# A change to a kernel

A Trainium2 kernel in Tile. Each change is traced through the code before it is run; then its result is given, and at the end why.

## The inputs

From the reference program:

~~~python
D_MODEL = 1024
BATCH = 1
SEQ = 256
DEPTH = 1
DEC_BATCH = 1
DEC_SEQ = 1024
PAST_LEN = 128
N_GROUPS = 4
D_POOL = D_MODEL
D_CONV = D_MODEL
D_FNET = D_MODEL
G_POOL = D_POOL // N_GROUPS
G_FNET = D_FNET // N_GROUPS
POOL_WINDOWS = (2, 4, 8, 16)
CONV_WIDTH = 31
CONV_PAD = CONV_WIDTH // 2
D_FF = 4 * D_MODEL
D_PLE = 256
N_BRANCH = 3
D_IN = D_POOL + 2 * D_CONV + D_FNET + N_BRANCH * D_MODEL
SPLITS = (D_POOL, D_POOL + 2 * D_CONV, D_POOL + 2 * D_CONV + D_FNET)
EPS = 1e-6
kernel_name = "hybrid_pool_conv_fourier_encoder"
_first_inputs = setup_inputs
_narrow_inputs = setup_inputs
~~~

The reference program's inputs, by name, type and shape:

~~~text
x_prompt: float32 [1, 256, 1024]
x_sample: float32 [1, 1024, 1024]
p_prompt: float32 [1, 1, 256, 256]
p_sample: float32 [1, 1, 1024, 256]
norm_mix_g: float32 [1, 1024]
w_in: float32 [1, 1024, 7168]
b_gate: float32 [1, 3072]
pool_w: float32 [1, 4, 256, 256]
pool_scale: float32 [1, 1024]
conv_w: float32 [1, 31, 1024]
conv_b: float32 [1, 1024]
conv_ln_g: float32 [1, 1024]
conv_ln_b: float32 [1, 1024]
conv_out_w: float32 [1, 1024, 1024]
fnet_w: float32 [1, 4, 256, 256]
w_o: float32 [1, 1024, 1024]
norm_ff_g: float32 [1, 1024]
w_ff1: float32 [1, 1024, 4096]
w_ff2: float32 [1, 4096, 1024]
norm_ple_g: float32 [1, 1024]
w_ple_gate: float32 [1, 1024, 1024]
w_ple_proj: float32 [1, 256, 1024]
final_norm_g: float32 [1024]
~~~

## The kernel

This version passes the check below. Parts that the changes do not touch are left out, as marked.

~~~python
from collections import deque
import numpy as np
import concourse.bass as bass
import concourse.tile as tile
from concourse import mybir
F32 = mybir.dt.float32
F32R = mybir.dt.float32r
AF = mybir.ActivationFunctionType
ALU = mybir.AluOpType
P = 128
KT = 8
S = 1024
R = 256
T = S + R
SLOT = 1288
WIDE = 1328
GAP = 15
TAPS = 31
CW = S + GAP + R
NB = ((0, 512), (512, 512), (1024, 256))
EW, OW = 642, 638
EPS = 1e-6
V_GMIX, V_GFF, V_GPLE, V_GFIN, V_BG, V_PS, V_CB, V_LG, V_LB, V_CWT = 0, 8, 16, 24, 32, 56, 64, 72, 80, 88
NV = V_CWT + KT * TAPS
NEDGE = 4 * 40
NCONST = NV + P + 10 + 1 + 4 + NEDGE
class Weights:
    def __init__(self, nc, pool, units):
        self.nc, self.pool, self.units = nc, pool, units
        self.raw, self.split = {}, {}
        self.loaded = self.prepared = self.at = 0
    def load(self, upto, parts=1):
        todo = []
        while self.loaded < min(upto, len(self.units)):
            i = self.loaded
            if self.units[i][1] is not None:
                self.raw[i] = self.pool.tile([P, 1024], F32, tag="wr", bufs=2, name=f"wr{i}")
# ... lines 38 to 46 left out
    def load_into(self, tiles):
        for t in tiles:
            self.nc.sync.dma_start(out=t[:, :1024], in_=self.units[self.loaded][1])
            self.raw[self.loaded] = t[:, :1024]
            self.loaded += 1
    def prepare_parts(self, parts):
        raw = self.raw.pop(self.prepared)
        hi, lo = self.operands()
        for c in range(0, 1024, 1024 // parts):
            cols = slice(c, c + 1024 // parts)
            self.nc.vector.tensor_copy(out=hi[:, cols], in_=raw[:, cols])
            self.nc.vector.tensor_tensor(out=lo[:, cols], in0=raw[:, cols], in1=hi[:, cols].bitcast(F32),
                                         op=ALU.subtract)
            yield
    def operands(self):
        i = self.prepared
        self.prepared += 1
        self.split[i] = tuple(self.pool.tile([P, 1024], F32R, tag=t, bufs=3, name=f"{t}{i}") for t in ("wh", "wl"))
        return self.split[i]
    def prepare(self, upto):
        nc = self.nc
        while self.prepared < min(upto, len(self.units)):
            i = self.prepared
            self.load(i + 1)
            raw = self.raw.pop(i)
            eng = self.units[i][0]
            hi, lo = self.operands()
            if eng in "dq":
                nc.vector.tensor_copy(out=hi, in_=raw)
            else:
                nc.scalar.activation(out=hi, in_=raw, func=AF.Copy)
            (nc.gpsimd if eng in "pq" else nc.vector).tensor_tensor(
                out=lo, in0=raw, in1=hi[:, :].bitcast(F32), op=ALU.subtract)
    def next(self, ahead=2, loads=3):
        i = self.at
        self.at += 1
        self.prepare(i + 1 + ahead)
        self.load(i + loads + ahead)
        return self.split.pop(i)
def trunk_tile(tc, nc, a):
    from contextlib import ExitStack
    with ExitStack() as ctx:
        _trunk(ctx, tc, nc, a)
def _trunk(ctx, tc, nc, a):
    cp = ctx.enter_context(tc.tile_pool(name="const", bufs=1))
    wp = ctx.enter_context(tc.tile_pool(name="wts", bufs=2))
    bp = ctx.enter_context(tc.tile_pool(name="big", bufs=1))
    dp = ctx.enter_context(tc.tile_pool(name="spill", bufs=1, space=bass.MemoryType.DRAM))
    pm = ctx.enter_context(tc.tile_pool(name="pm", bufs=2, space=bass.MemoryType.PSUM))
    pq = ctx.enter_context(tc.tile_pool(name="pq", bufs=2, space=bass.MemoryType.PSUM))
    ctx.enter_context(tc.manual_schedule(engines={mybir.EngineType.SP}))
    dve, act, pe, pool, sp = nc.vector, nc.scalar, nc.tensor, nc.gpsimd, nc.sync
    BUFS = dict(R=16, F=8, v=2, c=2, q=2, s=3)
    count = [0]
    def slot(tag, dt=F32, name="x"):
        count[0] += 1
        cols = WIDE if tag in "vc" else SLOT
        return bp.tile([P, cols], dt, tag=tag, bufs=BUFS[tag], name=f"{name}{count[0]}")
    def spill(cols, name):
        count[0] += 1
        return dp.tile([P, cols], F32, tag=f"{name}{count[0]}", name=f"d_{name}{count[0]}")
    def mm_psum():
        count[0] += 1
        return pm.tile([P, 1536], F32, tag="mm", name=f"mm{count[0]}")
    def sm_psum():
        count[0] += 1
        return pq.tile([P, 512], F32, tag="sm", name=f"sm{count[0]}")
    def f32(ap):
        return ap.bitcast(F32)
    cst = cp.tile([P, NCONST], F32, name="cst")
# ... lines 117 to 126 left out
    mean_col = cp.tile([P, 1], F32, name="mean_col")
    dve.memset(mean_col, 1.0 / 1024.0)
    def vec(base, i):
        return cst[:, base + i:base + i + 1]
    bg = deque()
    def pump(budget):
        while bg and budget > 0:
            try:
                budget -= next(bg[0])
            except StopIteration:
                bg.popleft()
    def drain():
        pump(1e9)
    def passes(ps, w, x, wc, xo, blocks, first, last, between=None):
        (wh, wl), (xh, xl) = w, x
        for n, (ww, xx) in enumerate(((wh, xh), (wh, xl), (wl, xh))):
            for po, xb, size in blocks:
                ins = pe.matmul(ps[:, po:po + size], ww[:, wc:wc + P], xx[:, xo + xb:xo + xb + size],
                                start=first and n == 0, stop=last and n == 2)
                if between:
                    next(between, None)
        return ins
    TB = tuple((b, b, n) for b, n in NB)
    def mtile(ps, w, xs, wcs, blocks=TB, xo=0, first=True, last=True):
        for j, (x, wc) in enumerate(zip(xs, wcs)):
            passes(ps, w, x, wc, xo, blocks, first and j == 0, last and j == len(xs) - 1)
    def split(src, tag, name, cols=T, lo_tag=None, eng=dve):
        hi = slot(tag, dt=F32R, name=name + "h")
        lo = slot(lo_tag or tag, dt=F32R, name=name + "l")
        act.activation(out=hi[:, :cols], in_=src[:, :cols], func=AF.Copy)
        eng.tensor_tensor(out=lo[:, :cols], in0=src[:, :cols], in1=f32(hi[:, :cols]), op=ALU.subtract)
        return hi, lo
    def token_rsqrt(ss, lo=0, hi=T):
        n = (hi - lo) // P
        pc = sm_psum()
        for _ in token_sums(pc, ss, lo, hi):
            pass
        return rsqrt_of(pc, n)
    def token_sums(pc, ss, lo=0, hi=T):
        for j in range((hi - lo) // P):
            pe.matmul(pc[:, j:j + 1], ss[:, lo + j * P:lo + (j + 1) * P], ones_col, start=True, stop=True)
            yield
    def rsqrt_of(pc, n):
        count[0] += 1
        c = cp.tile([P, 10], F32, tag="cmp", bufs=2, name=f"cmp{count[0]}")
        r = cp.tile([P, 10], F32, tag="cmr", bufs=2, name=f"cmr{count[0]}")
        dve.tensor_scalar(out=c[:, :n], in0=pc[:, :n], scalar1=1.0 / 1024.0, scalar2=EPS,
                          op0=ALU.mult, op1=ALU.add)
        pool.tensor_tensor(out=r[:, :n], in0=c[:, :n], in1=mhalf[:, :n], op=ALU.pow)
        return r
    def token_rows(r, dst, lo=0, hi=T, by_dma=True):
        n = (hi - lo) // P
        if by_dma:
# ... lines 180 to 182 left out
            rt = cp.tile([10, P], F32, tag="cmt", bufs=1, name=f"cmt{count[0]}")
            act.activation(out=rt[:n, :], in_=ps[:n, :P], func=AF.Copy)
            d = dp.tile([1, T], F32, tag=f"rt{count[0]}", name=f"d_rt{count[0]}")
# ... lines 186 to 195 left out
    def token_stat(ss, dst, by_dma=True):
        token_rows(token_rsqrt(ss), dst, by_dma=by_dma)
    def stat_steps(ss, dst, k0, k1):
        r = []
        return {k0: lambda: r.append(token_rsqrt(ss)), k1: lambda: token_rows(r[0], dst)}
# ... lines 201 to 222 left out
    def row_tile(name):
        count[0] += 1
        return cp.tile([P, T], F32, tag="rb", bufs=1, name=f"{name}_{count[0]}")
    W = Weights(nc, wp, units)
    K8 = [k * P for k in range(KT)]
    def pool_raw(b, tag):
        t = slot(tag, name="wpr")
        sp.dma_start(out=t[:, :1024], in_=a["w_pool"][b])
        return t
    PARTS = (slice(0, 512), slice(512, T)), (slice(0, T),)
# ... lines 233 to 243 left out
    F = []
    for k in range(KT):
        t = slot("F", name="xT")
        sp.dma_start(out=t[:, :T], in_=a["xT"][k])
# ... lines 248 to 253 left out
    ph, mw_t, mw_d, X = [], [], [], []
    ss = slot("c", name="ss")
    def square(k):
        if k == 0:
            act.activation(out=ss[:, :T], in_=F[k][:, :T], func=AF.Square)
        else:
            sq = slot("v", name="sq")
            if k == 1:
                pool.tensor_tensor(out=sq[:, :T], in0=F[k][:, :T], in1=F[k][:, :T], op=ALU.mult)
            else:
                act.activation(out=sq[:, :T], in_=F[k][:, :T], func=AF.Square)
            dve.tensor_tensor(out=ss[:, :T], in0=ss[:, :T], in1=sq[:, :T], op=ALU.add)
    def proj(ps, w, i, k, between=None):
        passes(ps, w, ph[k], k * 512 + (i % 4) * P, 0, TB, k == 0, k == 1, between)
    prj = {}
    def proj_out(i, ps):
        st = slot("R" if i < 5 else "s", name="prj")
        act.activation(out=st[:, :T], in_=ps[:, :T], func=AF.Copy)
        prj[i] = st
    def proj_spill(i):
        sp.dma_start(out=proj_d[:, i * T:(i + 1) * T], in_=prj.pop(i)[:, :T])
# ... lines 275 to 287 left out
    def channel_map_out(g, pm_, ps_):
        t = slot("cv"[g % 2], dt=F32R, name="mw")
        for src, h, l, n in ((pm_[:, :512], t[:, :512], t[:, 512:1024], 512),
                             (ps_[:4], mid[0][:4, g * 256:(g + 1) * 256], mid[1][:4, g * 256:(g + 1) * 256], 256)):
            act.activation(out=h, in_=src, func=AF.Copy)
            dve.tensor_tensor(out=l, in0=src, in1=f32(h), op=ALU.subtract)
        mw_t.append(t)
    def xn_scale(k):
        dve.scalar_tensor_tensor(out=F[k][:, :T], in0=F[k][:, :T], scalar=vec(V_GMIX, k), in1=rb,
                                 op0=ALU.mult, op1=ALU.mult)
    def pool_slots():
        return slot("R", dt=F32R, name="wph"), slot("R", dt=F32R, name="wpl")
    def pool_split(raw, hi, lo):
        dve.tensor_copy(out=hi[:, :1024], in_=raw[:, :1024])
        dve.tensor_tensor(out=lo[:, :1024], in0=raw[:, :1024], in1=f32(hi[:, :1024]), op=ALU.subtract)
    first_u = []
    def fold_step(g, h, eng=act):
        w, m = W.next(0, 1), wp[g // 2]
        ps = mm_psum()
        b = (g % 2) * 512
# ... lines 308 to 325 left out
        out = st[:, :1024].rearrange("p (n k j) -> p n k j", n=2, k=4)
        if eng is dve:
            dve.tensor_copy(out=out, in_=src)
        else:
# ... lines 330 to 332 left out
    def map_step(g, w):
        return g, *channel_map(g, w, sm_psum(), sm_psum()[:, :256])
    xnh = []
    def xn_hi(k):
        hi = slot("R", dt=F32R, name="xnh")
        xnh.append(hi)
        return act.activation(out=hi[:, :T], in_=F[k][:, :T], func=AF.Copy)
    def xn_lo(k, eng=dve):
        lo = slot("R", dt=F32R, name="xnl")
        ins = eng.tensor_tensor(out=lo[:, :T], in0=F[k][:, :T], in1=f32(xnh[k][:, :T]), op=ALU.subtract)
        X.append((xnh[k], lo))
        return ins
    E = mybir.EngineType
    with tc.manual_schedule(engines={E.PE, E.DVE, E.Activation, E.Pool}):
        steps = W.prepare_parts(2)
        for k in range(2):
            hi, lo = slot("R", dt=F32R, name="ph"), slot("R", dt=F32R, name="pl")
            next(steps)
            for cols in PARTS[k]:
                act.activation(out=hi[:, cols], in_=pt[k][:, cols], func=AF.Copy)
                dve.tensor_tensor(out=lo[:, cols], in0=pt[k][:, cols], in1=f32(hi[:, cols]), op=ALU.subtract)
            ph.append((hi, lo))
        for _ in steps:
            pass
        ct = slot("R", dt=F32R, name="ct")
        raws = [slot("R", name="wr") for _ in range(2)]
        wp = [pool_slots(), None]
        W.prepare(2)
        w = W.next(0, 1)
        pss = [mm_psum(), mm_psum()]
        for k, blocks, inner in ((0, TB[:1], 1), (0, TB[1:], 1), (1, TB, 0)):
# ... lines 364 to 376 left out
        square(2)
        pool.dma_start(out=ct[:, :1156], in_=a["dft"][4][:, :1156])
        proj_out(1, pss[1])
        square(3)
        W.load_into(raws)
        def proj_tile(i):
            ps = mm_psum()
            proj(ps, w, i, 0)
            proj(ps, w, i, 1)
            return ps
# ... lines 387 to 389 left out
        proj_out(3, proj_tile(3))
        w = W.next(0, 0)
        ps = proj_tile(4)
        square(6)
# ... lines 394 to 420 left out
        mid = [slot("q", dt=F32R, name="mid") for _ in range(2)]
        wf = W.next(0, 1)
        channel_map_out(*map_step(0, wf))
        fold_step(0, 0)
# ... lines 425 to 432 left out
        xn_scale(0)
        wf = W.next(0, 1)
        channel_map_out(*map_step(2, wf))
        xn_hi(0)
# ... lines 437 to 465 left out
        xn_scale(6)
        xn_lo(5, pool)
        xn_hi(6)
        xn_lo(6)
# ... lines 470 to 472 left out
        for t in mw_t:
            mw_d.append(spill(1024, "mw"))
            sp.dma_start(out=mw_d[-1], in_=f32(t[:, :1024]))
        wu = [W.next(0, 3), W.next(0, 3)]
        pss_u = [mm_psum(), mm_psum()]
        for k in range(10):
            for n in range(2):
                j = k - 2 * n
                if 0 <= j < KT:
                    passes(pss_u[n], wu[n], X[j], K8[j], 0, TB, j == 0, j == KT - 1)
    msp_d = dp.tile([16, 1024], F32, tag="msp", name="d_msp")
    for n, t in enumerate((mid[0], mid[1], mid[0], mid[0])):
# ... lines 485 to 509 left out
        bufs = [slot("c", name="w1"), slot("c", name="w2")]
# ... lines 511 to 530 left out
    def pair(xs, blocks=TB, between=()):
        between = dict(between)
        ws = [W.next(), W.next(1)]
        pss = [mm_psum(), mm_psum()]
        for k in range(len(xs) + 2):
# ... lines 536 to 544 left out
    def single():
        w = W.next()
        ps = mm_psum()
        for j in range(KT):
            ins = passes(ps, w, X[j], K8[j], 0, TB, j == 0, j == KT - 1)
            if j in inside:
                with tc.issue_after(ins.ins):
                    inside.pop(j)()
        return ps
    def up_evac(i, ps):
        u = slot("v", name="up")
        for c0, c1 in ((0, 8), (1032, 1040), (1296, 1304)):
            pool.memset(u[:, c0:c1], 0.0)
        act.activation(out=u[:, 8:1032], in_=ps[:, :S], func=AF.Copy)
        act.activation(out=u[:, 1040:1296], in_=ps[:, S:T], func=AF.Copy)
        return u
    gate_d = []
    def gate(i):
        ps = single()
        st = slot("s", name="gt")
        act.activation(out=st[:, :T], in_=ps[:, :T], func=AF.Sigmoid, bias=vec(V_BG, i))
        d = spill(T, "gate")
        act.dma_start(out=d, in_=st[:, :T])
        gate_d.append(d)
    Z = []
    def zsplit(k):
        Z.append(split(F[k], "svcqFFFF"[k], "z", lo_tag="svcqFFFs"[k]))
        yield 1.4
    def fold_weights(g):
        p, m = slot("s", name="wf"), slot("s", name="wf")
        act.dma_start(out=p[:, :1024], in_=w_in[16 + 2 * g])
        act.dma_start(out=m[:, :1024], in_=w_in[17 + 2 * g])
        t = row_tile("wf")
        dve.tensor_tensor(out=t[:, :1024], in0=p[:, :1024], in1=m[:, :1024], op=ALU.add)
        yield 1.14
        dve.tensor_tensor(out=m[:, :1024], in0=p[:, :1024], in1=m[:, :1024], op=ALU.subtract)
        act.dma_start(out=folded[g], in_=t[:, :1024])
        act.dma_start(out=folded[4 + g], in_=m[:, :1024])
        yield 1.14
    fold_q = [fold(k) for k in range(KT)]
    for i, ps in enumerate(pss_u):
        bg.append(pooled(7 - i, up_evac(i, ps)))
# ... lines 587 to 589 left out
    for i in range(2, 8):
# ... lines 591 to 596 left out
        with tc.issue_after(last[0].ins), tc.issue_after(last[1].ins):
            pump(13)
    bg.extend(zsplit(k) for k in range(KT - 1))
    for i in range(2):
        gate(i)
        pump(13)
    bg.append(zsplit(KT - 1))
    drain()
    EB = ((0, 0, 322), (512, 322, 320))
    OB = ((0, 0, 320), (512, 320, 318))
    u_d = {}
    def u_evac(key, ps, blocks, cols):
# ... lines 609 to 613 left out
        if key == ("e", "sp"):
            d = dp.tile([16, EW], F32, tag="usp", name="d_usp")
# ... lines 616 to 621 left out
    for g in range(4):
        w = W.next()
        ps = mm_psum()
        mtile(ps, w, Z, K8, EB)
        u_evac(("e", g), ps, EB, EW)
    wh, wl = W.next()
    dve.tensor_copy(out=wh.rearrange("p (k j) -> p k j", k=KT)[:, :, 4:8],
                    in_=f32(wl.rearrange("p (k j) -> p k j", k=KT)[:, :, 0:4]))
    ps = mm_psum()
    for k in range(KT):
        for n in range(2):
            for po, xb, size in EB:
                pe.matmul(ps[:, po:po + size], wh[:, K8[k]:K8[k] + P], Z[k][n][:, xb:xb + size],
                          start=k == 0 and n == 0, stop=k == KT - 1 and n == 1)
    u_evac(("e", "sp"), ps, EB, EW)
    for g in range(4):
        w = W.next()
        ps = mm_psum()
        mtile(ps, w, Z, K8, OB, xo=EW)
        u_evac(("o", g), ps, OB, OW)
    C = [None] * 8
# ... lines 643 to 649 left out
        dve.tensor_scalar(out=acc[1][:, :CW], in0=v[:, 1:1 + CW], scalar1=wt(1), scalar2=None, op0=ALU.mult)
        yield .9
        for tap in range(2, TAPS):
            d = acc[tap % 2]
            dve.scalar_tensor_tensor(out=d[:, :CW], in0=v[:, tap:tap + CW], scalar=wt(tap), in1=d[:, :CW],
                                     op0=ALU.mult, op1=ALU.add)
            yield 1.48
        c = slot("F", name="vc")
        C[i] = c
        for o0, n, s0 in ((0, S, 0), (S, R, S + GAP)):
            dve.tensor_tensor(out=c[:, o0:o0 + n], in0=acc[0][:, s0:s0 + n], in1=acc[1][:, s0:s0 + n], op=ALU.add)
        yield 1.4
        if i == 0:
            t = slot("q", name="lsum")
            lsum.append(t)
            act.activation(out=t[:, :T], in_=c[:, :T], func=AF.Copy)
        else:
            t = lsum[0]
            dve.tensor_tensor(out=t[:, :T], in0=t[:, :T], in1=c[:, :T], op=ALU.add)
        yield 1.4
    SW, waiting, free = [], deque(), []
    def swish_splits():
        while free and waiting:
            SW.append(split(C[waiting.popleft()], "R", "sw"))
            yield 1.4
    def layernorm():
        t = lsum[0]
        mu = slot("v", name="mu")
        def mean():
            for b, n in NB:
                ps = sm_psum()
                pe.matmul(ps[:, :n], mean_col.to_broadcast([P, P]), t[:, b:b + n], start=True, stop=True)
                act.activation(out=mu[:, b:b + n], in_=ps[:, :n], func=AF.Copy)
        inside[6] = mean
        yield 1e9
        ss = slot("v", name="lss")
        for i in range(8):
            c = C[i]
            dve.tensor_tensor(out=c[:, :T], in0=c[:, :T], in1=mu[:, :T], op=ALU.subtract)
            yield 1.4
            if i == 0:
                act.activation(out=ss[:, :T], in_=c[:, :T], func=AF.Square)
            else:
                sq = slot("c", name="lsq")
                act.activation(out=sq[:, :T], in_=c[:, :T], func=AF.Square)
                dve.tensor_tensor(out=ss[:, :T], in0=ss[:, :T], in1=sq[:, :T], op=ALU.add)
                yield 1.4
        rb = row_tile("rb")
        inside.update(stat_steps(ss, rb, 2, 6))
        yield 1e9
        yield 1e9
        for i in range(8):
            c = C[i]
            dve.tensor_tensor(out=c[:, :T], in0=c[:, :T], in1=rb, op=ALU.mult)
            yield 1.4
            sg = slot("c", name="sw")
            act.activation(out=c[:, :T], in_=c[:, :T], func=AF.Identity, scale=vec(V_LG, i), bias=vec(V_LB, i))
            act.activation(out=sg[:, :T], in_=c[:, :T], func=AF.Sigmoid)
            dve.tensor_tensor(out=c[:, :T], in0=c[:, :T], in1=sg[:, :T], op=ALU.mult)
            yield 1.4
            waiting.append(i)
            yield from swish_splits()
    for i in range(8):
        pg = single()
        sg = slot("s", name="sg")
        act.activation(out=sg[:, :T], in_=pg[:, :T], func=AF.Sigmoid)
        pump(13.5)
        pa = single()
        v = slot("v", name="vp")
        for c0 in (0, GAP + S, GAP + S + GAP + R):
            pool.memset(v[:, c0:c0 + GAP], 0.0)
        dve.tensor_tensor(out=v[:, GAP:GAP + S], in0=pa[:, :S], in1=sg[:, :S], op=ALU.mult)
        dve.tensor_tensor(out=v[:, 2 * GAP + S:2 * GAP + T], in0=pa[:, S:T], in1=sg[:, S:T], op=ALU.mult)
        bg.append(conv(i, v))
        pump(12)
        for n in range(2 if i < 7 else 0):
            gate(2 + 2 * i + n)
            pump(13.5)
    bg.append(layernorm())
    for i in range(16, 24):
        gate(i)
        if i == 23:
            free.append(True)
            bg.appendleft(swish_splits())
        pump(13.5)
    drain()
    def reload(d, tag="s", name="rl", cols=T, dt=F32):
        t = slot(tag, dt=dt, name=name)
        (pool if dt == F32R else sp).dma_start(out=t[:, :cols], in_=d)
        return t
    X = SW
    M = [None] * 8
    D = [None] * 4
    def dft_load(i, tag):
        D[i] = slot(tag, dt=F32R, name="dft")
        pool.dma_start(out=D[i], in_=a["dft"][i])
    def contribute(m, gt, product):
        if M[m] is None:
            M[m] = slot("F", name="m")
            product(M[m])
        else:
            product(gt)
            dve.tensor_tensor(out=M[m][:, :T], in0=M[m][:, :T], in1=gt[:, :T], op=ALU.add)
    def conv_out(m, ps, gt):
        contribute(m, gt, lambda d: dve.tensor_tensor(
            out=d[:, :T], in0=ps[:, :T], in1=gt[:, :T], op=ALU.mult))
    def pool_out(m, r, gt):
        contribute(m, gt, lambda d: dve.scalar_tensor_tensor(
            out=d[:, :T], in0=r[:, :T], scalar=vec(V_PS, m), in1=gt[:, :T], op0=ALU.mult, op1=ALU.mult))
    MW, UP = {}, {}
    def m_load(g):
        t = MW[g] = slot("v", dt=F32R, name="mw")
        pool.dma_start(out=t[:, :1024], in_=mw_d[g])
        pool.dma_start(out=t[:16, 1024:1280], in_=msp_d[:, g * 256:(g + 1) * 256])
    def u_load(par, g):
        UP[(par, g)] = reload(u_d[(par, g)], "c", "u" + par, 2 * (EW if par == "e" else OW), F32R)
    def usp_load():
        nonlocal usp
        usp = slot("R", dt=F32R, name="usp")
        pool.dma_start(out=usp[:16, :EW], in_=u_d[("e", "sp")])
    usp = None
    PAIRS = ((("e", 0), ("e", 128)), (("e", 256), ("e", 384)), (("e", 512), ("o", 0)),
             (("o", 127), ("o", 254)), (("o", 382), ("o", 510)))
    def channel_dft(g, loc):
        ue, uo = UP[("e", g)], UP.pop(("o", g))
        mw = MW[g]
        for j, pair in enumerate(PAIRS):
            ps = sm_psum()
            t = slot("R", dt=F32R, name="pp")
            for q, (par, c0) in enumerate(pair):
                out = ps[:, q * 256:(q + 1) * 256]
                u, width, mo = (ue, EW, 0) if par == "e" else (uo, OW, 256)
                for z, (uu, mm) in enumerate(((0, mo), (0, 512 + mo), (width, mo))):
                    pe.matmul(out, u[:, uu + c0:uu + c0 + P], mw[:, mm:mm + 256],
                              start=z == 0, stop=par == "o" and z == 2)
                if par == "e":
                    pe.matmul(out, usp[:16, c0:c0 + P], mw[:16, 1024:1280], start=False, stop=True)
                loc[(par, c0)] = ((t, q * 256), (t, 512 + q * 256))
            act.activation(out=t[:, :512], in_=ps[:, :512], func=AF.Copy)
            dve.tensor_tensor(out=t[:, 512:1024], in0=ps[:, :512], in1=f32(t[:, :512]), op=ALU.subtract)
            if j == 2 and g == 0:
                last_tokens(g, loc, sm_psum()[:, :4])
            if j == len(PAIRS) - 1 and g < 3:
                u_load("o", g + 1)
            yield
    def last_tokens(g, loc, ps):
        ue, mw = UP.pop(("e", g)), MW.pop(g)
        for ct in range(2):
            out = ps[:, 2 * ct:2 * ct + 2]
            for z, (uu, mm) in enumerate(((0, 0), (0, 512), (EW, 0))):
                pe.matmul(out, mw[:, mm + ct * P:mm + (ct + 1) * P], ue[:, uu + EW - 2:uu + EW],
                          start=z == 0, stop=False)
            pe.matmul(out, mw[:16, 1024 + ct * P:1024 + (ct + 1) * P], usp[:16, EW - 2:EW],
                      start=False, stop=True)
        if g < 3:
            u_load("e", g + 1)
        count[0] += 1
        last = loc["last"] = cp.tile([P, 8], F32, tag="last", bufs=2, name=f"last{count[0]}")
        if g == 0:
            last_evac(last, ps)
    def last_evac(last, ps):
        for ct in range(2):
            dve.tensor_tensor(
                out=last[:, 4 * ct:4 * ct + 4].rearrange("p (i s) -> p i s", i=2),
                in0=ps[:, 2 * ct:2 * ct + 2, None].to_broadcast([P, 2, 2]), in1=last_scale, op=ALU.mult)
    ungated, gated = deque(), deque()
    def gate_mult(eng):
        m, y, gt = ungated.popleft()
        eng.tensor_tensor(out=y[:, :T], in0=y[:, :T], in1=gt[:, :T], op=ALU.mult)
        gated.append((m, y))
    def gate_add():
        m, y = gated.popleft()
        dve.tensor_tensor(out=M[m][:, :T], in0=M[m][:, :T], in1=y[:, :T], op=ALU.add)
    def position_dft(m, loc):
        g, ct = divmod(m, 2)
        gt = reload(gate_d[16 + m])
        ps = mm_psum()
        def tab(i, o0, n):
            return D[i][:, o0:o0 + n], D[i + 1][:, o0:o0 + n]
        def terms(out, *ts):
            for j, (key, (hi, lo)) in enumerate(ts):
                (th, oh), (tl, ol) = loc[g][key]
                for n, (t, off, c) in enumerate(((th, oh, hi), (tl, ol, hi), (th, oh, lo))):
                    pe.matmul(out, t[:, off + ct * P:off + (ct + 1) * P], c,
                              start=j == 0 and n == 0, stop=j == len(ts) - 1 and n == 2)
        terms(ps[:, 0:258], (("e", 0), tab(0, 0, 258)), (("e", 128), tab(0, 258, 258)))
        yield
        terms(ps[:, 1024:1280], (("e", 256), tab(2, 0, 256)), (("e", 384), tab(2, 256, 256)))
        yield
        if ct == 1 and g < 3:
            last_tokens(g + 1, loc[g + 1], ps[:, 260:264])
            yield
        terms(ps[:, 512:768], (("o", 127), tab(0, 516, 256)), (("o", 254), tab(0, 772, 256)))
        yield
        terms(ps[:, 768:1024], (("o", 382), tab(2, 512, 256)), (("o", 510), tab(2, 768, 256)))
        yield
        terms(ps[:, 1280:1536], (("e", 512), tab(2, 1024, 256)), (("o", 0), tab(0, 1028, 256)))
        yield
        be, bo = bs[:, 512 * ct:512 * ct + 256], bs[:, 512 * ct + 256:512 * ct + 512]
        act.activation(out=bs[:, 512 * ct:512 * ct + 512], in_=ps[:, 512:1024], func=AF.Copy)
        y = slot("s" if m == 7 else "q", name="y")
        if ct == 1 and g < 3:
            last_evac(loc[g + 1]["last"], ps[:, 260:264])
        add = [loc[g]["last"][:, 4 * ct + n:4 * ct + n + 1] for n in range(4)]
        for e in range(2):
            dve.scalar_tensor_tensor(out=y[:, 2 * e:512:4], in0=ps[:, e:256:2], scalar=add[e],
                                     in1=be[:, e::2], op0=ALU.add, op1=ALU.subtract)
            dve.scalar_tensor_tensor(out=y[:, 1020 + 2 * e:512:-4], in0=ps[:, 2 - e:256:2], scalar=add[e],
                                     in1=be[:, 2 - e::2], op0=ALU.add, op1=ALU.add)
        dve.tensor_tensor(out=y[:, 1:512:2], in0=ps[:, 1024:1280], in1=bo, op=ALU.subtract)
        dve.tensor_tensor(out=y[:, 1023:512:-2], in0=ps[:, 1024:1280], in1=bo, op=ALU.add)
        yield
        act.activation(out=y[:, 512:513], in_=ps[:, 256:257], func=AF.Identity, bias=add[0])
        for e in range(2):
            act.activation(out=y[:, S + e:T:2], in_=ps[:, 1280 + e:1536:2], func=AF.Identity, bias=add[2 + e])
        ungated.append((m, y, gt))
        yield
    steps = [("conv", 0), ("conv", 1)] + [("pool", 0), ("pool", 1)]
    steps += [s for m in range(2, 5) for s in (("conv", m), ("pool", 2 * m - 2), ("pool", 2 * m - 1))]
    steps += [("conv", m) for m in range(5, 8)]
    def step_load(kind, m):
        if kind == "conv":
            return reload(gate_d[8 + m], "s", "gt")
        return reload(pooled_d[m], "vc"[m % 2], "pl"), reload(gate_d[m], "q", "gt")
    loc = [{} for _ in range(4)]
    ahead = deque(step_load(*s) for s in steps[:2])
    for n, (kind, m) in enumerate(steps):
        if n + 2 < len(steps):
            ahead.append(step_load(*steps[n + 2]))
        now = ahead.popleft()
        if kind == "pool":
            pool_out(m, *now)
            continue
        if m == 5:
            m_load(0)
            m_load(1)
            u_load("e", 0)
            u_load("o", 0)
        if m == 7:
            first = channel_dft(0, loc[0])
            inside.update({0: lambda: (usp_load(), dft_load(0, "R")),
                           1: lambda: dft_load(1, "R"),
                           2: lambda: (dft_load(2, "R"), dft_load(3, "R"))})
            inside.update({k: lambda: next(first) for k in range(4, KT)})
        if m == 0:
            pss = pair(X)
        ps = pss[m] if m < 2 else single()
        if m < 7:
            conv_out(m, ps, now)
    X = []
    bs = row_tile("bs")
    with tc.manual_schedule(engines={E.PE, E.DVE, E.Activation, E.Pool}):
        for _ in first:
            pass
        dve.tensor_tensor(out=now[:, :T], in0=ps[:, :T], in1=now[:, :T], op=ALU.mult)
        gated.append((7, now))
        for g in range(3):
            if g < 2:
                m_load(g + 2)
            pos = [position_dft(2 * g + ct, loc) for ct in range(2)]
            chan = channel_dft(g + 1, loc[g + 1])
            for c in "0000C00C1C011C+1C111":
                if c == "+":
                    gate_mult(pool)
                    gate_add()
                else:
                    next(chan if c == "C" else pos[int(c)])
            for _ in chan:
                pass
            for _ in pos[1]:
                pass
            if g < 2:
                gate_mult(pool)
            gate_add()
        pos = [position_dft(6 + ct, loc) for ct in range(2)]
        X += [split(M[k], "R", "mg", eng=(pool, dve)[k]) for k in range(2)]
        gate_mult(pool)
        for _ in pos[0]:
            pass
        X += [split(M[2], "R", "mg")]
        for _ in pos[1]:
            pass
        gate_mult(dve)
        gate_mult(dve)
        while gated:
            gate_add()
    X += [split(M[k], "R", "mg") for k in range(3, KT)]
    H = [None] * 8
    ss = None
    def square_sum(i, ss, h, lo=0, hi=T, tag="v", sq_tag="q"):
        if ss is None:
            ss = slot(tag, name="hss")
            act.activation(out=ss[:, lo:hi], in_=h[:, lo:hi], func=AF.Square)
        else:
            sq = slot(sq_tag, name="hsq")
            act.activation(out=sq[:, lo:hi], in_=h[:, lo:hi], func=AF.Square)
            dve.tensor_tensor(out=ss[:, lo:hi], in0=ss[:, lo:hi], in1=sq[:, lo:hi], op=ALU.add)
        return ss
    def scaled_split(h, g, name):
        hi = slot("R", dt=F32R, name=name + "h")
        lo = slot("R", dt=F32R, name=name + "l")
        act.activation(out=hi[:, :T], in_=h[:, :T], func=AF.Copy, scale=g)
        dve.scalar_tensor_tensor(out=lo[:, :T], in0=h[:, :T], scalar=g, in1=f32(hi[:, :T]),
                                 op0=ALU.mult, op1=ALU.subtract)
        return hi, lo
    def h_evac(i, ps):
        nonlocal ss
        x = reload(a["xT"][i])
        H[i] = slot("F", name="h")
        dve.tensor_tensor(out=H[i][:, :T], in0=ps[:, :T], in1=x[:, :T], op=ALU.add)
        ss = square_sum(i, ss, H[i])
    for i, ps in enumerate(pair(X)):
        h_evac(i, ps)
    for i in range(2, 8):
        h_evac(i, single())
    X = [scaled_split(H[k], vec(V_GFF, k), "hn") for k in range(KT)]
    rb = row_tile("rb")
    stat = stat_steps(ss, rb, 2, 4)
    ss = None
    XP = []
    for j in range(8):
        hid = []
        pss = pair(X, between=stat) if j == 0 else []
        for i in range(4):
            if j == 0 and i < 2:
                ps = pss[i]
            else:
                ps = single()
            t = slot("s", name="ff")
            dve.scalar_tensor_tensor(out=t[:, :T], in0=ps[:, :T], scalar=0.0, in1=rb, op0=ALU.max, op1=ALU.mult)
            act.activation(out=t[:, :T], in_=t[:, :T], func=AF.Square)
            hi = slot(("v", "v", "c", "c")[i], dt=F32R, name="hh")
            lo = slot(("q", "q", "s", "s")[i], dt=F32R, name="hl")
            act.activation(out=hi[:, :T], in_=t[:, :T], func=AF.Copy)
            dve.tensor_tensor(out=lo[:, :T], in0=t[:, :T], in1=f32(hi[:, :T]), op=ALU.subtract)
            hid.append((hi, lo))
        for q in range(4):
            w = W.next()
            pss2 = [mm_psum(), mm_psum()]
            for ks in ((0, 1), (2, 3)) if q == 0 else ((0, 1, 2, 3),):
                for n in range(2):
                    mtile(pss2[n], w, [hid[k] for k in ks], [k * 256 + n * P for k in ks],
                          first=ks[0] == 0, last=ks[-1] == 3)
            for n in range(2):
                h = H[2 * q + n]
                dve.tensor_tensor(out=h[:, :T], in0=h[:, :T], in1=pss2[n][:, :T], op=ALU.add)
                if j == 7:
                    XP.append(scaled_split(h, vec(V_GPLE, 2 * q + n), "hp"))
                    ss = square_sum(2 * q + n, ss, h, tag="s", sq_tag="R" if q < 3 else "q")
    rb2 = slot("v", name="rb2")
    stat = stat_steps(ss, rb2, 2, 4)
    kept = {}
    fs = None
    def first_gate(i, ps, pj):
        nonlocal fs
        t = slot("s", name="pg")
        for po, xo, m in TB[:2]:
            dve.tensor_tensor(out=t[:, xo:xo + m], in0=ps[:, po:po + m], in1=rb2[:, xo:xo + m], op=ALU.mult)
        act.activation(out=t[:, :S], in_=t[:, :S], func=AF.Sigmoid)
        yield
        dve.tensor_tensor(out=t[:, :S], in0=t[:, :S], in1=pj[:, :S], op=ALU.mult)
        dve.tensor_tensor(out=H[i][:, :S], in0=H[i][:, :S], in1=t[:, :S], op=ALU.add)
        yield
        sq = slot("q", name="hsq")
        act.activation(out=sq[:, :S], in_=H[i][:, :S], func=AF.Square)
        yield
        if fs is None:
            fs = sq
        else:
            dve.tensor_tensor(out=fs[:, :S], in0=fs[:, :S], in1=sq[:, :S], op=ALU.add)
    pss = pair(XP, TB[:2], stat)
    for i in range(8):
        pj = slot("s", name="pj")
        act.dma_start(out=pj[:, :S], in_=proj_d[:, i * T:i * T + S])
        if i < 2:
            ps = pss[i]
        else:
            w = W.next() if i < 7 else W.next(0, 4)
            if i > 4:
                kept[i] = w
            ps = mm_psum()
            mtile(ps, w, XP, K8, TB[:2])
        steps = first_gate(i, ps, pj)
        if i < 7:
            for _ in steps:
                pass
        if i == 3:
            pj2 = [slot("c", name="pj") for _ in range(2)]
            for h in range(2):
                sp.dma_start(out=pj2[h][:, :4 * R].rearrange("p (k t) -> p k t", t=R),
                             in_=proj_d.rearrange("p (k t) -> p k t", t=T)[:, 4 * h:4 * h + 4, S:T])
    with tc.manual_schedule(engines={E.PE, E.DVE, E.Activation, E.Pool}):
        next(steps)
        wk = slot("v", name="wk")
        tk = slot("s", name="tk")
        order = (7, 6, 5, 0, 1, 2, 3, 4)
        fs2 = wk[:, :R]
        pss = {}
        def quarter(t, n):
            return t[:, (n % 4) * R:(n % 4 + 1) * R]
        def gate_a(n):
            t = quarter(tk, n)
            dve.tensor_tensor(out=t, in0=pss[n][:, :R], in1=rb2[:, S:T], op=ALU.mult)
            act.activation(out=t, in_=t, func=AF.Sigmoid)
        def gate_b(n):
            i = order[n]
            t = quarter(tk, n)
            h = H[i][:, S:T]
            dve.tensor_tensor(out=t, in0=t, in1=quarter(pj2[i // 4], i), op=ALU.mult)
            dve.tensor_tensor(out=h, in0=h, in1=t, op=ALU.add)
        def gate_c(n, eng, between=lambda: None):
            i = order[n]
            h = H[i][:, S:T]
            sq = wk[:, (1 + n % 4) * R:(2 + n % 4) * R] if n else fs2
            act.activation(out=sq, in_=h, func=AF.Square)
            between()
            if n:
                eng.tensor_tensor(out=fs2, in0=fs2, in1=sq, op=ALU.add)
            act.activation(out=quarter(hy[i // 4], i), in_=h, func=AF.Copy, scale=vec(V_GFIN, i))
        def out_first(i, eng):
            y = H[i][:, :S]
            if eng is dve:
                dve.scalar_tensor_tensor(out=y, in0=y, scalar=vec(V_GFIN, i), in1=rb[:, :S],
                                         op0=ALU.mult, op1=ALU.mult)
            else:
                eng.tensor_tensor(out=y, in0=y, in1=rb[:, :S], op=ALU.mult)
            sp.dma_start(out=a["yT"][i][:, :S], in_=y)
        by_dve = {4: (0, 1), 5: (2,), 6: (3,)}
        by_pool = {4: (4,), 7: (5,)}
        base = W.at
        for n, i in enumerate(order):
            w = kept[i] if i in kept else W.next(0, 1)
            if n == 3:
                r = token_rsqrt(fs, 0, S)
                W.prepare(base + 3)
            if n == 4:
                hy = [slot("q", name="hy") for _ in range(2)]
                token_rows(r, rb, 0, S, by_dma=False)
            pss[n] = mm_psum()
            mtile(pss[n], w, XP, K8, ((0, S, R),))
            if n > 1:
                gate_b(n - 2)
            for m in {4: (0, 1)}.get(n, (n - 3,) if n > 4 else ()):
                gate_c(m, pool)
            for k in by_dve.get(n, ()):
                out_first(k, dve)
            if n < 2:
                next(steps)
            if n == 7:
                gate_b(6)
                gate_c(5, dve)
                gate_c(6, dve, lambda: gate_a(7))
            else:
                gate_a(n)
            if n == 1:
                next(steps, None)
            if n == 0:
                W.load_into([slot("s", name="wr") for _ in range(2)])
            for k in by_pool.get(n, ()):
                out_first(k, pool)
            if n != 2:
                W.prepare(base + n + 1)
            if 0 < n < 3:
                k = 3 + n
                act.activation(out=H[k][:, :S], in_=H[k][:, :S], func=AF.Copy, scale=vec(V_GFIN, k))
        gate_b(7)
        gate_c(7, dve)
        out_first(6, dve)
        r = token_rsqrt(fs2, 0, R)
        out_first(7, dve)
        token_rows(r, rb, S, T, by_dma=False)
        for q in (2, 3, 0, 1):
            y = hy[q // 2][:, (q % 2) * 2 * R:(q % 2 + 1) * 2 * R].rearrange("p (k t) -> p k t", t=R)
            dve.tensor_tensor(out=y, in0=y, in1=rb[:, None, S:T].to_broadcast([P, 2, R]), op=ALU.mult)
            (sp, act)[q % 2].dma_start(out=a["yT"][2 * q:2 * q + 2, :, S:T].rearrange("k p t -> p k t"), in_=y)
def _round12(x):
    m, e = np.frexp(x.astype(np.float32).astype(np.float64))
    return np.ldexp(np.round(m * 4096.0) / 4096.0, e).astype(np.float32)
def _dft_tables():
    t = np.zeros((5, P, SLOT), np.float64)
    s = np.arange(P)[:, None].astype(np.float64)
    pi = np.pi
    def put(i, o, v):
        t[i, :, o:o + v.shape[1]] = v
    e = np.arange(258)[None, :]
    d = np.arange(256)[None, :]
    odd = 2 * d + 1
# ... lines 1137 to 1169 left out
        def factor(size, t):
            cnt = min(t + h - 1, size - 1) - max(t - h, 0) + 1
            return win / cnt
# ... lines 1173 to 1178 left out
def _layout(i):
    f = np.float32
    def unit(w, m):
        return w.reshape(KT, P, m, P).transpose(2, 1, 0, 3).reshape(m, P, KT * P)
    out = {}
    out["xT"] = np.ascontiguousarray(np.concatenate([i["x_sample"][0], i["x_prompt"][0]], 0).T).reshape(KT, P, T)
    out["pT"] = np.ascontiguousarray(np.concatenate([i["p_sample"][0, 0], i["p_prompt"][0, 0]], 0).T).reshape(2, P, T)
    w = i["w_in"][0]
# ... lines 1187 to 1206 left out
    def cols_of(v, n):
        return v.reshape(n, P).T
    cst = [cols_of(i[n], m) for n, m in (
        ("norm_mix_g", 8), ("norm_ff_g", 8), ("norm_ple_g", 8), ("final_norm_g", 8), ("b_gate", 24),
        ("pool_scale", 8), ("conv_b", 8), ("conv_ln_g", 8), ("conv_ln_b", 8))]
    cst.append(i["conv_w"][0].reshape(TAPS, KT, P).transpose(2, 1, 0).reshape(P, KT * TAPS))
    cst += [np.eye(P, dtype=f), np.full((P, 10), -0.5, f), np.ones((P, 1), f),
            np.broadcast_to(np.array([1 / 512, -1 / 512, 1 / 256, -1 / 256], f), (P, 4)),
# ... lines 1215 to 1218 left out
def kernel(**inputs):
    import concourse.bacc as bacc
    from concourse.bass_utils import run_bass_kernel_spmd
    arrays = _layout({k: np.asarray(v) for k, v in inputs.items()})
    nc = bacc.Bacc("TRN2", target_bir_lowering=False, num_devices=1)
    aps = {k: nc.dram_tensor(f"in_{k}", v.shape, F32, kind="ExternalInput").ap() for k, v in arrays.items()}
    aps["yT"] = nc.dram_tensor("out_yT", (KT, P, T), F32, kind="ExternalOutput").ap()
    with tile.TileContext(nc) as tc:
        trunk_tile(tc, nc, aps)
    res = run_bass_kernel_spmd(nc, [{f"in_{k}": v for k, v in arrays.items()}], core_ids=[0])
    y = res.results[0]["out_yT"].reshape(1024, T)
    return (np.ascontiguousarray(y[:, S:].T).reshape(1, R, 1024), np.ascontiguousarray(y[:, :S].T).reshape(1, S, 1024))
~~~

## The check

Each version is built for the chip and then run in the instruction-level simulator with its race detector on. The run must end, and the outputs must be finite and agree with the reference within bounds. A version can fail by a data race, a semaphore race, a deadlock, NaN or inf, wrong values, a read of memory that it has not written, or a refusal by the build. The simulator fills memory that was never written with NaN and refuses most reads of bytes that still belong to an earlier tile. Tile gives a tile its slot at its first write; tiles of one tag take their slots in the order in which the code first writes them, while other ready work may be reordered; a deadlock over slots is found when the kernel is built.

## Change 1, to the kernel above

~~~diff
--- before.py
+++ after.py
@@ -916,24 +916,29 @@
                     next(chan if c == "C" else pos[int(c)])
             for _ in chan:
                 pass
-            for _ in pos[1]:
-                pass
+            if g == 2:
+                X += [split(M[k], "R", "mg", eng=(dve, pool)[k]) for k in range(2)]
+            next(pos[1])
+            gate_mult(pool)
             if g < 2:
-                gate_mult(pool)
-            gate_add()
+                gate_add()
         pos = [position_dft(6 + ct, loc) for ct in range(2)]
-        X += [split(M[k], "R", "mg", eng=(pool, dve)[k]) for k in range(2)]
+        for _ in range(6):
+            next(pos[0])
+        X += [split(M[2], "R", "mg")]
+        next(pos[0])
         gate_mult(pool)
-        for _ in pos[0]:
-            pass
-        X += [split(M[2], "R", "mg")]
-        for _ in pos[1]:
-            pass
-        gate_mult(dve)
-        gate_mult(dve)
-        while gated:
-            gate_add()
-    X += [split(M[k], "R", "mg") for k in range(3, KT)]
+        for _ in range(6):
+            next(pos[1])
+        X += [split(M[3], "R", "mg")]
+        gate_add()
+        gate_add()
+        next(pos[1])
+        gate_mult(pool)
+    X += [split(M[k], "R", "mg") for k in range(4, 6)]
+    gate_add()
+    gate_add()
+    X += [split(M[k], "R", "mg") for k in range(6, KT)]
     H = [None] * 8
     ss = None
     def square_sum(i, ss, h, lo=0, hi=T, tag="v", sq_tag="q"):
~~~

### Trace

1. The diff, hunk by hunk.
- End of the `for g in range(3)` body: the exhausting loop over `pos[1]` becomes `next(pos[1])`. `gate_mult(pool)` now runs for every g, and `gate_add()` only for `g < 2`. For `g == 2`, the splits of `M[0]` and `M[1]` come first, with engines (dve, pool). Tags touched: R, q, s.
- After the loop, for g = 3: six `next(pos[0])`, a split of `M[2]`, `next(pos[0])`, `gate_mult(pool)`, six `next(pos[1])`, a split of `M[3]`, two `gate_add()`, `next(pos[1])`, `gate_mult(pool)`. Tags R, q, s; PSUM tag `mm`.
- After the manual block: splits of `M[4]` and `M[5]`, two `gate_add()`, splits of `M[6]` and `M[7]`. The splits take tag R.

2. Does a bare `next(pos[1])` leave work undone or raise StopIteration? The yields of `position_dft` are five after `terms`, one after the evacuation into `y`, and one after `ungated.append`. That is 7. With `ct == 1 and g < 3` there is one more after `last_tokens`, giving 8.
The string "0000C00C1C011C+1C111" holds seven 0s (4+2+1), seven 1s (1+2+1+3), five Cs and one +. `pos[0]` therefore reaches its 7th yield, appended to `ungated`, before the "+". `pos[1]` stops at its 7th of 8. The new `next(pos[1])` is the 8th, which runs the `S + e` activations and `ungated.append`. The counts match.

3. Does g = 3 have the right counts? With `g < 3` false, `ct = 1` has 7 yields. Both generators get 6 + 1. The sixth yield is the evacuation `yield` and the seventh follows `ungated.append((m, y, gt))`, so each `gate_mult` comes after its append. Nothing after the 7th yield does work.

4. The two queues, by hand. Before the loop `gated.append((7, now))` gives gated [7].
- g = 0: "+" multiplies 0, giving [7, 0], and adds 7, giving [0]. The end multiplies 1, giving [0, 1], and adds 0, giving [1].
- g = 1: "+" multiplies 2 and adds 1, giving [2]. The end multiplies 3 and adds 2, giving [3].
- g = 2: "+" multiplies 4 and adds 3, giving [4]. The end multiplies 5, giving [4, 5]. `if g < 2: gate_add()` is skipped.
- g = 3: after `next(pos[0])`, 6 is multiplied, giving [4, 5, 6]. After six trips of `pos[1]`, two adds take 4 and 5. Then 7 is multiplied, giving [6, 7], and both are added outside the block.
No pop meets an empty queue, and each entry is added once.

5. Are the splits taken from finished `M` tiles? `M[0]` is added at the end of g = 0, `M[1]` at the "+" of g = 1, `M[2]` at the end of g = 1, and `M[3]` at the "+" of g = 2. All precede their splits. `M[4]` and `M[5]` are added before the block ends; `M[6]` and `M[7]` are added just before the last splits. X is filled in order 0 to 7, so the values would be right.

6. Tag R, `R=16`. When `M[0]` and `M[1]` are split, the live tiles are the four `dft` tables and the five `pp` tiles of group 3. The `usp` tile has its last read in `last_tokens(3)`, the third step of `pos[1]` for g = 2, already issued. The `pp` tiles of group 2 have their last matmuls in the sixth step of that generator, also issued.
The sum is 4 + 5 + 4 = 13, and `M[2]` makes 15. `M[3]` would make 17, but the five `terms` steps of m = 7 are all issued by then. The tables and `pp` tiles are therefore released by PE work that lies ahead of the split, and no wait there turns back on itself.

7. PSUM tag `mm`, two buffers. The bank of m = 6 needs the release of m = 4, whose last readers are in its 7th step, long issued. The bank of m = 7 needs the release of m = 5, whose last readers are the activations of the new `next(pos[1])`. These follow only the hi copies of `M[0]` and `M[1]` on the Activation queue. Those copies wait on R slots that earlier PE work frees, so this closes.

8. Tag s, `s=3`. `now` goes at the first "+". For g = 3 the tiles are `gt6`, `gt7` and y of m = 7 (`slot("s" if m == 7 else "q", name="y")`). `gt5` is last read by the end-of-g=2 `gate_mult(pool)`, and `gt6` by the next one. At most three are live at once: `gt6` is consumed by `gate_mult(pool)` before `pos[1]` starts, so this tag has room.

9. Tag q, `q=2`. Every y with m below 7 takes a q slot at its first write in the evacuation step, a DVE `scalar_tensor_tensor`. It holds that slot until its last reader, the DVE add in `gate_add`.
- g = 0: y0 and y1. y0 is added at the end of g = 0, so one is free.
- g = 1: y2 is written beside y1. "+" adds 1. y3 is written beside y2, which is added at the end.
- g = 2: y4 is written beside y3. "+" adds 3. y5 is written beside y4. Formerly the unconditional `gate_add()` at the end added 4 here. That add is now skipped, so y4 and y5 both stay live.
- g = 3: the six `next(pos[0])` include the sixth step, which writes y6, m = 6, tag q. Both slots are held.

10. Who can free one of them before y6 is written? `gated` is [4, 5]. The only later readers are the two `gate_add()` calls after six trips of `pos[1]`. Both are `dve.tensor_tensor`, and they stand behind y6's first write on the DVE.
The block is `tc.manual_schedule(engines={E.PE, E.DVE, E.Activation, E.Pool})`, which by its name and arguments keeps the DVE in code order, so the adds are not hoisted. The write of y6 waits for the release of y4 or y5. That release waits for an add behind the write on the same queue, which the Trainium skill describes as strict FIFO for the VectorE. This is a cycle that no timing removes.

11. Remaining places. `split(..., eng=pool)` on `M[1]` reads and writes SBUF only, like the split of `M[0]` that already ran with `pool` in the kernel before the change, so GpSimd may run it. `gate_mult(pool)` on y also touches only SBUF. `bs` columns are split by `512 * ct`, so the two halves do not overlap. The left-out parts are not needed for this.

12. Weighing. Queue counts, values, R, s and PSUM all close. The q tag does not: three y tiles (4, 5, 6) need two slots while the freeing add is ordered after the third tile's first write. Without a fixed DVE order, the ready add of 4 could move ahead; the manual schedule covering the DVE rules that out. The forecast is a slot deadlock, found when the kernel is built.

Verdict before the run: it deadlocks (chance of passing: 4 in 100).

### Result

The version deadlocked.

~~~text
DeadlockException: Deadlock detected!
Tile wh80_7635 (needed by I-7637, InstTensorCopy from kernel.py::75) is waiting for a slot of tag 'wh' of pool 'wts' (bufs=3); all of that tag's slots are held by wh77_6611, wh78_6692, wh79_7470.
Tile y514_7385 (needed by I-7386, InstTensorScalarPtr from kernel.py::855) is waiting for a slot of tag 'q' of pool 'big' (bufs=2); all of that tag's slots are held by y495_7232, y507_7330.
Tile mm530_7476 (needed by I-7478, InstMatmult from kernel.py::144) is waiting for a slot of tag 'mm' of pool 'pm' (bufs=2); all of that tag's slots are held by mm513_7353, mm518_7402.
If the tiles on a line above must be live at the same time, raise bufs= for their tag or give some of them another tag.
  line 1231, in kernel: with tile.TileContext(nc) as tc:
~~~

## Trying a fix

Steps 9 and 10 found this fault: the message's y514, waiting at line 855 for tag q (bufs=2), is y6, while y495 and y507 are y4 and y5. One deferred `gate_add()` has to precede m = 6's evacuation, with the total unchanged.

~~~diff
--- before.py
+++ after.py
@@ -924,4 +924,5 @@
                 gate_add()
         pos = [position_dft(6 + ct, loc) for ct in range(2)]
+        gate_add()
         for _ in range(6):
             next(pos[0])
@@ -932,5 +933,4 @@
             next(pos[1])
         X += [split(M[3], "R", "mg")]
-        gate_add()
         gate_add()
         next(pos[1])
~~~

The moved add retires y4, so y6 is written beside y5 alone. The queue goes [4, 5], [5], [5, 6], [6], [6, 7], and the two outer adds empty it. `M[4]` and `M[5]` are still finished before their splits. The risk is a second wait on R, where the lo tile of `M[3]` needs a release by m = 7's matmuls; these do not depend on it. The `wh` and `mm` waits look like consequences. Chance of passing: 88 in 100.

The patched version passed the check.

The pass confirms that y4's earlier release cures the fault and that the R wait at `M[3]` closes; the patched version was not run on a chip. "has to precede" is too strong: y6 could instead take a tag with room, as the message suggests. Given up is the deferral of `M[4]`'s add past the evacuations of m = 6 and m = 7 and the splits of `M[2]` and `M[3]`; the second hunk only keeps the count.

## Why change 1 failed

Tile frees a slot only after its tile's last access, here a read, and a manually scheduled engine keeps code order. A first write therefore cannot wait for a reader that stands behind it on that engine. The limit is printed as `q=2` in `BUFS` and as `bufs=2` in the message. In the passing kernel, the unconditional `gate_add()` at the end of g = 2 retired y4 before m = 6 was evacuated.

On a chip. The build stops while the instructions are being ordered, so no program exists and nothing reaches a chip.

The trace in hindsight. The forecast was right, by the right cause. Steps 9 and 10 decided it, and both hold.

Step 10 read the fixed DVE order from the name and arguments of `manual_schedule`, an inference that the results fit. The failing run did not test steps 6 to 8 past the stall. The patched version did: with `R=16` and `s=3` unchanged, the later R, `s` and `mm` demands were met, and the `wh` and `mm` waits went without an edit of their own. No second fault showed.

To carry over. When a change delays or removes the consumer that frees a tile (here `gate_add`), recount the live tiles of that tag at each later first write against `bufs`, and check whether the freeing instruction must come after that write, by the code order of a manually ordered engine, as here, or through a chain of dependencies across engines.
